# A change to a kernel

A Trainium2 kernel in raw Bass. Each change is traced through the code before it is run; then its result is given, and at the end why.

## The inputs

From the reference program:

~~~python
D_MODEL = 1024
BATCH = 1
SEQ = 256
DEPTH = 1
CHUNK = 64
N_ATTN_HEADS = 8
HEAD_DIM = 64
ATTN_WIDTH = N_ATTN_HEADS * HEAD_DIM
CONV_GROUPS = 8
CONV_WIDTH_CH = 512
CONV_K = 3
Q_BLOCK = 128
FFN_HIDDEN = int(math.ceil(8 * D_MODEL / 3 / 256) * 256)
RMS_EPS = 1e-6
_COLS = [ATTN_WIDTH, ATTN_WIDTH, ATTN_WIDTH, N_ATTN_HEADS,
         CONV_WIDTH_CH, CONV_WIDTH_CH, CONV_WIDTH_CH,
         D_MODEL, D_MODEL]
IN_COLS = sum(_COLS)
_SPLITS = list(np.cumsum(_COLS)[:-1])
MEM_LEN = 256
RET_HEADS = 4
RET_HEAD_DIM = 128
RET_WIDTH = RET_HEADS * RET_HEAD_DIM
DIFF_HEADS = 4
DIFF_HALF_DIM = 64
DIFF_V_DIM = 2 * DIFF_HALF_DIM
DIFF_WIDTH = DIFF_HEADS * DIFF_V_DIM
MIX_WIDTH = RET_WIDTH + DIFF_WIDTH
IN_COLS_2 = 4 * RET_WIDTH + 3 * DIFF_WIDTH
MEM_HEADS = 4
MEM_HEAD_DIM = D_MODEL // MEM_HEADS
D_FF = 2816
CHUNK_2 = 128
EPS = 1e-6
NEG_BIG = -1e30
_drawn_inputs = setup_inputs
def setup_inputs(seed=0):
    out = dict(first_inputs(seed))
    for name, value in second_inputs(seed + 1).items():
        if name != "x":
            out[name + "_2"] = value
    return out
def setup_inputs(seed=0):
    import zlib
    import numpy as np
    out = dict(_drawn_inputs(seed))
    spreads = {}
    factors = {'norm_ffn1_2': 8.0,
     'norm_mix_2': 4.164,
     'ret_norm_2': 8.0,
     'diff_q_norm_2': 8.0,
     'diff_k_norm_2': 8.0,
     'diff_norm_2': 64.0,
     'norm_mem_q_2': 8.0,
     'norm_mem_kv_2': 8.0,
     'mem_q_norm_2': 8.0,
     'mem_k_norm_2': 8.0,
     'norm_ffn2_2': 26.08,
     'norm_out_2': 8.384}
    for name, (base, spread) in spreads.items():
        noise = np.random.default_rng([zlib.crc32(name.encode()), seed]).standard_normal(out[name].shape)
        drawn = base * np.exp(spread * noise) if base else spread * noise
        out[name] = __import__('jax').numpy.asarray(drawn.astype(out[name].dtype))
    for name, factor in factors.items():
        out[name] = (out[name] * factor).astype(out[name].dtype)
    return out
~~~

## The kernel

This version passes the check below. Parts that the changes do not touch are left out, as marked.

~~~python
from contextlib import ExitStack
import concourse.bass as bass
from concourse import mybir
F32 = mybir.dt.float32
F32R = mybir.dt.float32r
ALU = mybir.AluOpType
ACT = mybir.ActivationFunctionType
AX = mybir.AxisListType.X
P = 128
T = 256
D = 1024
KD = D // P
HID = 2816
PAIRS = HID // (2 * P)
CH = 2048
RING = 3
EPS = 1e-6
LAM_INIT = 0.2
Q, K, V, GB, GC, HC, GATE_C, GATE_A = 0, 2, 4, 6, 8, 10, 12, 16
BR0, BR1, OUT1, MEMK = 20, 22, 24, 28
FFN = [32, 69, 128]
MEMV = 65
DQ, DK, RV, RQ, RK, DV, RG = 102, 104, 106, 108, 110, 112, 114
OUT2, MEMQ, OUTM = 116, 120, 124
CHUNKS = 161
FFN_CHUNKS = 3 * PAIRS
def upnum(c):
    n = c if c < BR0 else c - 4
    for b in FFN:
        if c >= b + FFN_CHUNKS:
            n -= PAIRS
    return n
UP_FFN = [28, 54, 102]
assert all(upnum(b) == u for b, u in zip(FFN, UP_FFN))
A_TOKX, A_F, A_LOGF, A_CUM = 0, 1, 2, 3
A_KMEM = [4, 5, 7, 8]
A_TOKM = 6
A_DIFF = [9, 11, 12, 13]
A_TOK2 = 10
A_MEAN = [14, 15]
A_VAR = [16, 17]
A_DOUT = [18, 19]
A_QMEM = [20, 21, 22, 23]
H_KMEM, H_DIFF, H_VAR, H_DOUT, H_QMEM = 0, 4, 8, 10, 12
G_MIX_PRE, G_MIX_POST, G_FFN_PRE, G_FFN_POST = 0, 8, 16, 24
G_FFN1, G_MIX2, G_MEMQ, G_MEMKV, G_FFN2, G_OUT = 32, 40, 48, 56, 64, 72
CONV, RETN, DIFN, MQN, MKN, DQN, DKN, LAMQ, LAMK, BF = 80, 92, 93, 94, 96, 98, 99, 100, 101, 102
C_ID, C_ONE, C_BD, C_TRI, C_CAUSAL, C_END = 0, 128, 256, 384, 640, 896
def build(nc, a, out):
    with ExitStack() as ctx:
        def sb(name, shape, dt=F32):
            return ctx.enter_context(nc.sbuf_tensor(name, shape, dt))
        def sem(name):
            return ctx.enter_context(nc.semaphore(name))
# ... lines 55 to 58 left out
        act_hi = sb("act_hi", [P, KD, T], F32R)
        act_lo = sb("act_lo", [P, KD, T], F32R)
        mix_hi = sb("mix_hi", [P, KD, T], F32R)
        mix_lo = sb("mix_lo", [P, KD, T], F32R)
        ffn_hi = sb("ffn_hi", [P, 2, T], F32R)
        ffn_lo = sb("ffn_lo", [P, 2, T], F32R)
        k_mem = sb("k_mem", [P, KD, T])
        v_mem = sb("v_mem", [P, 2, D])
        rs = sb("rs", [P, T])
# ... lines 68 to 91 left out
        small = sb("small", [P, 64])
# ... lines 93 to 108 left out
        g_s, silu, u_s, h_T = (gate[:, 2 * i:2 * i + 2, :] for i in range(4))
# ... lines 110 to 125 left out
        eps = eps_t[:, :]
# ... lines 127 to 129 left out
        bank = [ctx.enter_context(nc.psum_tensor(f"bank{i}", [P, 512], F32)) for i in range(8)]
        pair = [b[:, :].rearrange("p (a t) -> p a t", a=2) for b in bank]
        quad = [b[:, :].rearrange("p (a t) -> p a t", a=4) for b in bank]
        UP, SUM, AUX, ACC = 0, 2, 3, 4
# ... lines 134 to 136 left out
        hi_done, lo_done, used, up_free = sem("hi_done"), sem("lo_done"), sem("used"), sem("up_free")
# ... lines 138 to 155 left out
        ffn_hi_done, ffn_lo_done = sem("ffn_hi_done"), sem("ffn_lo_done")
# ... lines 157 to 165 left out
        def _(sp):
            def slot(c):
                return c % RING
            def free(c):
                if isinstance(c, int) and c < RING:
                    return
                sp.wait_ge(lo_done, c - RING + 1)
            def whole(c, w, col, place):
                free(c)
                sp.dma_start(stage[:, place, :].rearrange("p (k n) -> p k n", k=KD),
                             w.rearrange("(k p) n -> p k n", p=P)[:, :, bass.ds(col, 2 * P)]
                             ).then_inc(landed[place], 16)
            def rows(c, w, r, n, col, width, place):
                free(c)
                sp.dma_start(stage[:, place, :].rearrange("p (k n) -> p k n", k=n),
                             w[bass.ds(r, n * P), col:col + width].rearrange("(k p) n -> p k n", p=P)
                             ).then_inc(landed[place], 16)
            def wholes(c, w, col, n):
                for i in range(n):
                    whole(c + i, w, col + 256 * i, slot(c + i))
            def feed_forward(base, w_g, g_col, w_u, u_col, w_d):
                whole(base, w_g, g_col, slot(base))
                whole(base + 1, w_u, u_col, slot(base + 1))
                with sp.Fori(0, PAIRS - 1) as t:
                    c = base + 2 + t * 3
                    whole(c, w_g, t * 256 + (g_col + 256), slot(base + 2))
                    rows(c + 1, w_d, t * 256, 2, 0, D, slot(base + 3))
                    whole(c + 2, w_u, t * 256 + (u_col + 256), slot(base + 4))
                last = base + FFN_CHUNKS - 1
                rows(last, w_d, (PAIRS - 1) * 256, 2, 0, D, slot(last))
            sp.dma_start(natural, a["x"][0].rearrange("(t p) d -> p t d", p=P)).then_inc(x_landed, 16)
            wholes(Q, w_in, 0, 6)
            wholes(GB, w_in, 1544, 14)
            for i in range(4):
                rows(BR0 + i, a["w_branch"][0, i // 2], 0, 4, 512 * (i % 2), 512, slot(BR0 + i))
            wholes(OUT1, a["w_out"][0], 0, 4)
# ... lines 202 to 211 left out
            for b in range(4):
                sp.wait_ge(nat_done, b + 1)
                sp.dma_start(out[0, P * (b // 2):P * (b // 2) + P, 512 * (b % 2):512 * (b % 2) + 512],
                             natural[:, b // 2, 512 * (b % 2):512 * (b % 2) + 512]).then_inc(stored, 16)
            sp.wait_ge(stored, 64)
        @block.tensor
        def _(pe):
            def three(dst, w, lo_w, x, lo_x, first, last, group=True):
                pe.matmul(dst, w, x, start=first, stop=False, skip_group_check=not group)
                pe.matmul(dst, w, lo_x, start=False, stop=False, skip_group_check=not group)
                return pe.matmul(dst, lo_w, x, start=False, stop=last, skip_group_check=not group)
            def up_bank(c, u):
                pe.wait_ge(lo_done, c + 1)
                if not isinstance(u, int) or u >= 2:
                    pe.wait_ge(up_free, u - 1)
            def up(c, hi, lo, ready=None, base=0, u=None, place=None, bank_no=None):
                u = upnum(c) if u is None else u
                place = c % RING if place is None else place
                dst = pair[UP + (u % 2 if bank_no is None else bank_no)]
                up_bank(c, u)
                wh = w_hi[:, place, :].rearrange("p (k n) -> p k n", k=KD)
                wl = w_lo[:, place, :].rearrange("p (k n) -> p k n", k=KD)
                for m in range(2):
                    for k in range(KD):
                        if m == 0 and ready is not None:
                            pe.wait_ge(ready, base + k + 1)
                        mm = three(dst[:, m, :], wh[:, k, m * P:m * P + P], wl[:, k, m * P:m * P + P],
                                   hi[:, k, :], lo[:, k, :], k == 0, k == KD - 1)
                mm.then_inc(used, 1)
            def up_tok(c, hi, lo):
                u, place = upnum(c), c % RING
                up_bank(c, u)
                wh = w_hi[:, place, :].rearrange("p (k n) -> p k n", k=KD)
                wl = w_lo[:, place, :].rearrange("p (k n) -> p k n", k=KD)
                for t in range(2):
                    for k in range(KD):
                        xs = slice(t * P, t * P + P)
                        mm = three(pair[UP + u % 2][:, t, :], hi[:, k, xs], lo[:, k, xs],
                                   wh[:, k, :], wl[:, k, :], k == 0, k == KD - 1)
                mm.then_inc(used, 1)
            def sums(n):
                pe.wait_ge(sq_done, n + 1)
                if n:
                    pe.wait_ge(std_done, n)
                pe.matmul(bank[SUM][:, 0:T], ones, sq_acc[:, 0, :], start=True, stop=False)
                pe.matmul(bank[SUM][:, 0:T], ones, sq_acc[:, 1, :], start=False, stop=True).then_inc(sum_done, 1)
            def aux(n):
                if n:
                    pe.wait_ge(aux_free, n)
            def turn_rs(n, which, norm):
                pe.wait_ge(rs_done, norm + 1)
                aux(n)
                pe.transpose(bank[AUX][:, 0:P], which[:, 0:P], ident)
                pe.transpose(bank[AUX][:, P:2 * P], which[:, P:T], ident).then_inc(aux_done, 1)
            def head_norm(n, j, mat, both):
                pe.wait_ge(hsq_done, j + 1)
                aux(n)
                if both:
                    pe.matmul(bank[AUX][:, 0:T], mat, h_sq[:, 0, :], start=True, stop=False)
                    mm = pe.matmul(bank[AUX][:, 0:T], mat, h_sq[:, 1, :], start=False, stop=True)
                else:
                    mm = pe.matmul(bank[AUX][:, :], mat, h_sq[:, :, :], start=True, stop=True)
                mm.then_inc(aux_done, 1)
            def logits(g, first, bias):
                qt, b = g // 4, g % 4
                nk = P * (qt + 1)
                if qt:
                    pe.wait_ge(lg_free, first + g - 3)
                for par_ in range(2):
                    dst = pair[ACC + b][:, par_, 0:nk]
                    mm = pe.matmul(dst, q_pad[:, par_, b, qt * P:qt * P + P], k_T[:, b, 0:nk],
                                   start=True, stop=not bias)
                    if bias:
                        mm = pe.matmul(dst, sel[:, 2 * b + par_, :], negc[:, 0:nk], start=False, stop=True)
                mm.then_inc(lg_done, 1)
            def ffn_chunk(c, base, f, i, first, place):
                pe.wait_ge(lo_done, c + 1)
                pe.wait_ge(ffn_lo_done, i + (f * PAIRS + 1))
                wh = w_hi[:, place, :].rearrange("p (k n) -> p k n", k=2)
                wl = w_lo[:, place, :].rearrange("p (k n) -> p k n", k=2)
                last = first == "last"
                for m in range(KD):
                    for k in range(2):
                        ms = slice(m * P, m * P + P)
                        mm = three(pair[ACC + m // 2][:, m % 2, :], wh[:, k, ms], wl[:, k, ms], ffn_hi[:, k, :],
                                   ffn_lo[:, k, :], first == "first" and k == 0 and m % 2 == 0, last and k == 1,
                                   group=False)
                    if last and m % 2 and m < KD - 1:
                        mm.then_inc(down_done, 1)
                mm.then_inc(used, 1)
            def feed_forward(f, prep, norm, extra=None):
                base, u0 = FFN[f], UP_FFN[f]
                up(base, act_hi, act_lo, act_lo_done, 8 * prep)
                if extra is not None:
                    extra()
                up(base + 1, act_hi, act_lo)
                sums(norm)
                s = [(base + 2 + j) % RING for j in range(3)]
                def body(t, first):
                    c = base + 2 + t * 3
                    up(c, act_hi, act_lo, u=u0 + 2 + t * 2, place=s[0], bank_no=0)
                    ffn_chunk(c + 1, base, f, t, first, s[1])
                    up(c + 2, act_hi, act_lo, u=u0 + 3 + t * 2, place=s[2], bank_no=1)
                body(0, "first")
                with pe.Fori(1, PAIRS - 1) as t:
                    body(t, "")
                ffn_chunk(base + FFN_CHUNKS - 1, base, f, PAIRS - 1, "last", (base + FFN_CHUNKS - 1) % RING)
            pe.wait_ge(const_landed, 16)
            pe.wait_ge(zeroed, 1)
            pe.wait_ge(par_landed, 16 * 24)
            pe.transpose(bank[SUM][:, 0:P], par_rows[:, :], ident).then_inc(par_turned, 1)
            pe.wait_ge(x_landed, 16)
            for b in range(4):
# ... lines 325 to 374 left out
            def turn_probs(e, tile, src, maps, e0):
                pe.wait_ge(p_done, tile + 1)
                if e >= 4 + e0:
                    pe.wait_ge(tp_free, e - 3)
                for i in range(4):
                    mm = pe.transpose(quad[ACC + (e - e0) % 4][:, i, :], src(maps + i), ident)
                mm.then_inc(tp_done, 1)
# ... lines 382 to 513 left out
            def mem_scores(h):
                pe.wait_ge(hn_done, H_QMEM + h + 1)
                if h >= 2:
                    pe.wait_ge(exp_done, 4 + h - 1)
                for t in range(2):
                    for i in range(2):
                        mm = pe.matmul(pair[ACC][:, t, :] if h % 2 == 0 else pair[ACC + 1][:, t, :],
                                       mem_T[:, 2 * h + i, t * P:t * P + P], k_mem[:, 2 * h + i, :],
                                       start=i == 0, stop=i == 1)
                mm.then_inc(lg_done, 1)
            def mem_turn(h):
                pe.wait_ge(p_done, 4 + h + 1)
                for k in range(2):
                    for t in range(2):
                        mm = pe.transpose(pair[ACC + 2][:, k, t * P:t * P + P],
                                          p_mem[:, 2 * h + t, k * P:k * P + P], ident)
                mm.then_inc(tp_done, 1)
            def mem_values(h):
                pe.wait_ge(tp_free, 9 + h + 1)
                if h:
                    pe.wait_ge(mixlo_done, 16 + 2 * h)
                for e in range(2):
                    for k in range(2):
                        d0 = (2 * h + e) * P
                        mm = pe.matmul(pair[ACC + 3][:, e, :], v_mem[:, k, d0:d0 + P], p_memT[:, h % 2, k, :],
                                       start=k == 0, stop=k == 1)
                mm.then_inc(pv_done, 1)
# ... lines 541 to 571 left out
        def _(act):
            copy, table_exp = ACT.Copy, ACT.Exp
            def hi(c, place=None):
                place = c % RING if place is None else place
                if isinstance(c, int):
                    act.wait_ge(landed[place], 16 * (c // RING + 1))
                    if c >= RING:
                        act.wait_ge(used, c - RING + 1)
                    act.activation(w_hi[:, place, :], stage[:, place, :], copy).then_inc(hi_done, 1)
            def hi_in_loop(t, first):
                place = first % RING
                act.wait_ge(landed[place], t * 16 + 16 * (first // RING + 1))
                act.wait_ge(used, t * 3 + (first - RING + 1))
                act.activation(w_hi[:, place, :], stage[:, place, :], copy).then_inc(hi_done, 1)
            def gained(col, pairs_done, after):
                for b in range(KD):
                    act.wait_ge(x_done, pairs_done + b // 2 + 1)
                    if b == 0 and after:
                        act.wait_ge(used, after)
                    act.activation(act_hi[:, b, :], x_T[:, b, :], copy,
                                   scale=par[:, col + b:col + b + 1]).then_inc(act_hi_done, 1)
            def deviation(n):
                act.wait_ge(sum_done, n + 1)
                if n:
                    act.wait_ge(rs_done, n)
                act.activation(std[:, :], bank[SUM][:, 0:T], ACT.Sqrt, bias=eps, scale=1.0 / D).then_inc(std_done, 1)
            def head_deviation(n, j, width, both):
                act.wait_ge(aux_done, n + 1)
                if j:
                    act.wait_ge(hn_done, j)
                to, of = (h_std[:, 0, :], bank[AUX][:, 0:T]) if both else (h_std[:, :, :], pair[AUX])
                act.activation(to, of, ACT.Sqrt, bias=eps, scale=1.0 / width).then_inc(aux_free, 1)
            def exps(tile, L, nk):
                act.wait_ge(max_done, tile + 1)
                o = 8 * (tile % 2)
                for m in range(8):
                    e = act.activation(L[:, m, 0:nk], L[:, m, 0:nk], table_exp, bias=nmax[:, o + m:o + m + 1],
                                       accum_out=psum_[:, o + m:o + m + 1])
                e.then_inc(exp_done, 1)
            def feed_forward(f):
                base, u0 = FFN[f], UP_FFN[f]
                def hidden(t, i):
                    act.wait_ge(up_free, t * 2 + (u0 + 2 * i + 1))
                    act.activation(silu, g_s, ACT.Silu).then_inc(silu_done, 1)
                def hidden_hi(t, i, after):
                    act.wait_ge(h_done, t + (f * PAIRS + i + 1))
                    if after is not None:
                        act.wait_ge(used, after)
                    act.activation(ffn_hi[:, :, :], h_T, copy).then_inc(ffn_hi_done, 1)
                def body(t):
                    hi_in_loop(t, base + 4)
                    hidden(t, 1)
                    hi_in_loop(t, base + 5)
                    if not (isinstance(t, int) and base + 6 + 3 * t >= CHUNKS):
                        hi_in_loop(t, base + 6)
                    hidden_hi(t, 1, t * 3 + (base + 4))
                hidden(0, 0)
                hidden_hi(0, 0, None if f == 0 else FFN[f - 1] + FFN_CHUNKS)
                with act.Fori(0, PAIRS - 2) as t:
                    body(t)
                body(PAIRS - 2)
            act.dma_start(const[:, :], a["consts"][:, 0:C_END]).then_inc(const_landed, 16)
            act.wait_ge(zeroed, 1)
            def rows(r, n, src, cols=P, at=0):
                act.dma_start(par_rows[r:r + n, at:at + cols], src).then_inc(par_landed, 16)
            for r, name in ((G_MIX_PRE, "norm_mix_pre"), (G_MIX_POST, "norm_mix_post"), (G_FFN_PRE, "norm_ffn_pre"),
                            (G_FFN_POST, "norm_ffn_post"), (G_FFN1, "norm_ffn1_2"), (G_MIX2, "norm_mix_2"),
# ... lines 639 to 662 left out
            act.wait_ge(wf_landed, 16)
            act.activation(wf_hi[:, :, 0:8], wf[:, :, :], copy).then_inc(wf_hi_done, 1)
            act.wait_ge(lam_done, 1)
            act.activation(lam_e, bank[SUM][:, 0:2], table_exp).then_inc(lamx_done, 1)
# ... lines 667 to 682 left out
            def conv_hi(b):
                act.wait_ge(y_done, b + 1)
                if b == 0:
                    act.wait_ge(aux_done, A_F + 1)
                act.activation(mix_hi[:, b, :], y_T[:, b % 2, :], copy).then_inc(mixhi_done, 1)
            def keep_probs(e, to):
                act.wait_ge(tp_done, e + 1)
                act.activation(to, quad[ACC + (e if e < 6 else e - 6) % 4], copy).then_inc(tp_free, 1)
# ... lines 691 to 710 left out
            for b in range(4):
                act.wait_ge(pv_done, b + 1)
                act.activation(mix_hi[0:64, 4 + b, :], pair[ACC + b][0:64, 0, :], copy)
                act.activation(mix_hi[64:P, 4 + b, :], pair[ACC + b][64:P, 1, :], copy).then_inc(mixhi_done, 1)
            hi(21)
            for i in range(8):
# ... lines 717 to 721 left out
            hi(24)
            act.wait_ge(used, GATE_A + 4)
            for i in range(4):
                if i == 2:
                    hi(25)
                act.wait_ge(merged, i + 1)
                act.activation(act_hi[:, 2 * i:2 * i + 2, :], gate_c[:, 2 * i:2 * i + 2, :], copy).then_inc(act_hi_done, 2)
            hi(26)
            hi(27)
            hi(28)
            for b in range(KD):
                act.wait_ge(memt_done, b // 2 + 1)
                if b == 0:
                    act.wait_ge(used, BR1 + 2)
                act.activation(mix_hi[:, b, :], mem_T[:, b, :], copy,
                               scale=par[:, G_MEMKV + b:G_MEMKV + b + 1]).then_inc(mem_hi_done, 1)
# ... lines 738 to 743 left out
            head_deviation(A_KMEM[0], H_KMEM, T, True)
            gained(G_FFN_PRE, 4, OUT1 + 4)
            hi(33)
            head_deviation(A_KMEM[1], H_KMEM + 1, T, True)
            hi(34)
            head_deviation(A_KMEM[2], H_KMEM + 2, T, True)
            hi(35)
            head_deviation(A_KMEM[3], H_KMEM + 3, T, True)
            deviation(3)
            feed_forward(0)
            hi(66)
            hi(67)
            deviation(4)
            hi(68)
            gained(G_FFN1, 8, FFN[0] + FFN_CHUNKS)
            hi(69)
            hi(70)
            hi(71)
            hi(72)
            deviation(5)
            feed_forward(1)
            hi(103)
            gained(G_MIX2, 12, FFN[1] + FFN_CHUNKS)
            hi(104)
            hi(105)
            deviation(6)
            hi(106)
            for j in range(4):
                hi(107 + j)
# ... lines 773 to 785 left out
            for i in range(2):
                act.wait_ge(up_free, upnum(RG + i) + 1)
                act.activation(rg_s[:, 2 * i:2 * i + 2, :], rg_s[:, 2 * i:2 * i + 2, :], ACT.Silu).then_inc(rg_done, 1)
            for b in range(2):
                head_deviation(A_VAR[b], H_VAR + b, P, False)
            for b in range(2):
                head_deviation(A_DOUT[b], H_DOUT + b, P, False)
            for b in range(4):
                src = ret_o if b < 2 else diff_o
                act.wait_ge(y_done, 4 + b + 1)
                if b == 0:
                    act.wait_ge(used, MEMV + 4)
                i = 2 * (b % 2)
                act.activation(mix_hi[:, 2 * b:2 * b + 2, :], src[:, i:i + 2, :], copy).then_inc(mixhi_done, 2)
            for c in range(118, 122):
                hi(c)
# ... lines 802 to 807 left out
            def mem_exps(h):
                act.wait_ge(max_done, 4 + h + 1)
                for t in range(2):
                    i = 2 * h + t
                    e = act.activation(p_mem[:, i, :], pair[ACC + h % 2][:, t, :], table_exp, bias=nmax[:, i:i + 1],
                                       scale=1.0 / 16, accum_out=psum_[:, i:i + 1])
                e.then_inc(exp_done, 1)
            def mem_out(h):
                act.wait_ge(tp_done, 9 + h + 1)
                act.activation(p_memT[:, h % 2, :, :], pair[ACC + 2], copy).then_inc(tp_free, 1)
            def mem_hi(h):
                act.wait_ge(pv_done, 5 + h + 1)
                if h == 0:
                    act.wait_ge(used, OUT2 + 4)
                act.activation(mix_hi[:, 2 * h:2 * h + 2, :], pair[ACC + 3], copy).then_inc(mixhi_done, 2)
            head_deviation(A_QMEM[0], H_QMEM, T, True)
            hi(126)
# ... lines 825 to 837 left out
            mem_out(3)
            mem_hi(3)
            for c in range(127, 130):
                hi(c)
            gained(G_FFN2, 20, MEMQ + 4)
            hi(130)
            hi(131)
            deviation(8)
            feed_forward(2)
            deviation(9)
            for b in range(4):
                act.wait_ge(res_turned, b + 1)
                act.activation(natural[:, b // 2, 512 * (b % 2):512 * (b % 2) + 512], bank[ACC + b][:, :], copy
                               ).then_inc(nat_done, 1)
        @block.vector
        def _(dve):
            steps = [0]
            def then(ins):
                steps[0] += 1
                ins.then_inc(dve_step, 1)
                dve.wait_ge(dve_step, steps[0])
            def over(r, n=2, p=slice(0, P)):
                return r[p, None, :].to_broadcast([p.stop - p.start, n, T])
            def lo(c):
                place = c % RING
                dve.wait_ge(hi_done, c + 1)
                dve.tensor_tensor(w_lo[:, place, :], stage[:, place, :], w_hi[:, place, :].bitcast(F32),
                                  ALU.subtract).then_inc(lo_done, 1)
            def lo_in_loop(t, first):
                place = first % RING
                dve.wait_ge(hi_done, t * 3 + (first + 1))
                dve.tensor_tensor(w_lo[:, place, :], stage[:, place, :], w_hi[:, place, :].bitcast(F32),
                                  ALU.subtract).then_inc(lo_done, 1)
            def gained(col, prep, blocks=range(KD)):
                for b in blocks:
                    dve.wait_ge(act_hi_done, 8 * prep + b + 1)
                    dve.scalar_tensor_tensor(act_lo[:, b, :], x_T[:, b, :], par[:, col + b:col + b + 1],
                                             act_hi[:, b, :].bitcast(F32), ALU.mult, ALU.subtract
                                             ).then_inc(act_lo_done, 1)
            def factor(n, to):
                dve.wait_ge(std_done, n + 1)
                dve.reciprocal(to[:, :], std[:, :]).then_inc(rs_done, 1)
                dve.wait_ge(rs_done, n + 1)
            def result(c):
                dve.wait_ge(used, c + 1)
                return pair[UP + upnum(c) % 2]
            def scaled(c, to, r):
                dve.tensor_tensor(to, result(c), over(r), ALU.mult).then_inc(up_free, 1)
            def scaled_tok(c, to, r):
                src = result(c)
                dve.tensor_scalar(to[0], src[:, 0, :], r[:, 0:1], None, ALU.mult)
                dve.tensor_scalar(to[1], src[:, 1, :], r[:, 1:2], None, ALU.mult).then_inc(up_free, 1)
            def keep_tok(n, to):
                dve.wait_ge(aux_done, n + 1)
                dve.tensor_copy(to[:, :], bank[AUX][:, 0:2 * P:P]).then_inc(aux_free, 1)
                dve.wait_ge(aux_free, n + 1)
            def head_norm(n, j, both, apply):
                dve.wait_ge(aux_free, n + 1)
                r = h_std[:, 0, :] if both else h_std[:, :, :]
                then(dve.reciprocal(r, r))
                apply(r).then_inc(hn_done, 1)
            def softmax_max(tile, L, nk):
                o = 8 * (tile % 2)
                dve.wait_ge(dve_step, steps[0])
                dve.tensor_reduce(nmax[:, o:o + 8], L[:, :, 0:nk], AX, ALU.max, negate=True).then_inc(max_done, 1)
            def inverse_sums(tile):
                o = 8 * (tile % 2)
                dve.wait_ge(exp_done, tile + 1)
                then(dve.reciprocal(prec[:, o:o + 8], psum_[:, o:o + 8]))
                return o
            def read_scores(g, first):
                qt, b = g // 4, g % 4
                nk = P * (qt + 1)
                L = L1 if qt else L0
                dve.wait_ge(lg_done, first + g + 1)
                for i in range(2):
                    m = 2 * b + i
# ... lines 915 to 921 left out
                ins.then_inc(lg_free, 1)
                dve.wait_ge(lg_free, first + g + 1)
            def feed_forward(f):
                base, u0 = FFN[f], UP_FFN[f]
                def gate_part(t, i):
                    dve.wait_ge(used, t * 3 + (base + (2 + 3 * (i - 1) if i else 0) + 1))
                    dve.tensor_tensor(g_s, pair[UP], over(rs), ALU.mult).then_inc(up_free, 1)
                def up_part(t, i):
                    n = f * PAIRS + i + 1
                    dve.wait_ge(used, t * 3 + (base + (4 + 3 * (i - 1) if i else 1) + 1))
                    dve.tensor_tensor(u_s, pair[UP + 1], over(rs), ALU.mult).then_inc(up_free, 1)
                    dve.wait_ge(up_free, t * 2 + (u0 + 2 * i + 2))
                    dve.wait_ge(silu_done, t + n)
                    dve.tensor_tensor(h_T, u_s, silu, ALU.mult).then_inc(h_done, 1)
                    dve.wait_ge(ffn_hi_done, t + n)
                    dve.tensor_tensor(ffn_lo[:, :, :], h_T, ffn_hi[:, :, :].bitcast(F32), ALU.subtract
                                      ).then_inc(ffn_lo_done, 1)
                def body(t):
                    lo_in_loop(t, base + 4)
                    gate_part(t, 1)
                    lo_in_loop(t, base + 5)
                    if not (isinstance(t, int) and base + 6 + 3 * t >= CHUNKS):
                        lo_in_loop(t, base + 6)
                    up_part(t, 1)
                gate_part(0, 0)
                up_part(0, 0)
                with dve.Fori(0, PAIRS - 2) as t:
                    body(t)
                body(PAIRS - 2)
            def down_ready(f, p):
                if p < 3:
                    dve.wait_ge(down_done, 3 * f + p + 1)
                else:
                    dve.wait_ge(used, FFN[f] + FFN_CHUNKS)
                return pair[ACC + p]
            def post_pair(p, col, count):
                for b in (2 * p, 2 * p + 1):
                    ins = dve.scalar_tensor_tensor(m_T[:, b, :], m_T[:, b, :], par[:, col + b:col + b + 1],
                                                   rs_post[:, :], ALU.mult, ALU.mult)
                then(ins)
                dve.tensor_tensor(x_T[:, 2 * p:2 * p + 2, :], x_T[:, 2 * p:2 * p + 2, :], m_T[:, 2 * p:2 * p + 2, :],
                                  ALU.add).then_inc(x_done, 1)
                dve.wait_ge(x_done, count + p + 1)
# ... lines 965 to 989 left out
            def query(c):
                src, b = result(c), 2 * (c - Q)
                dve.scalar_tensor_tensor(q_pad[0:64, 0, b:b + 2, :], src[0:64, :, :], 0.125, over(rs, p=slice(0, 64)),
                                         ALU.mult, ALU.mult)
                dve.scalar_tensor_tensor(q_pad[64:P, 1, b:b + 2, :], src[64:P, :, :], 0.125, over(rs, p=slice(64, P)),
                                         ALU.mult, ALU.mult).then_inc(up_free, 1)
# ... lines 996 to 1041 left out
            def normal(tile, L, nk):
                o = inverse_sums(tile)
                dve.tensor_tensor(L[:, :, 0:nk], L[:, :, 0:nk], prec[:, o:o + 8, None].to_broadcast([P, 8, nk]), ALU.mult
                                  ).then_inc(p_done, 1)
            def conv(b):
                dve.wait_ge(z_done, b // 2 + 1)
                if b >= 2:
                    dve.wait_ge(mixhi_done, b - 1)
                y = y_T[:, b % 2, :]
                for j in range(3):
                    w = par[:, CONV + 4 * j + b:CONV + 4 * j + b + 1]
                    if j == 0:
                        then(dve.tensor_scalar(y, z_T[:, b, 0:T], w, None, ALU.mult))
                    else:
                        then(dve.scalar_tensor_tensor(y, z_T[:, b, j:j + T], w, y, ALU.mult, ALU.add))
                dve.tensor_tensor(y, y, gb_T[:, b, :], ALU.mult).then_inc(y_done, 1)
            def conv_lo(b):
                dve.wait_ge(mixhi_done, b + 1)
                dve.tensor_tensor(mix_lo[:, b, :], y_T[:, b % 2, :], mix_hi[:, b, :].bitcast(F32), ALU.subtract
                                  ).then_inc(mixlo_done, 1)
# ... lines 1062 to 1116 left out
            def out1(p):
                dve.tensor_copy(m_T[:, 2 * p:2 * p + 2, :], result(OUT1 + p)).then_inc(up_free, 1)
# ... lines 1119 to 1126 left out
            for b in range(KD):
                dve.wait_ge(mem_hi_done, b + 1)
                dve.scalar_tensor_tensor(mix_lo[:, b, :], mem_T[:, b, :], par[:, G_MEMKV + b:G_MEMKV + b + 1],
                                         mix_hi[:, b, :].bitcast(F32), ALU.mult, ALU.subtract).then_inc(mem_lo_done, 1)
            out1(2)
            factor(1, rs_mem)
# ... lines 1133 to 1135 left out
            def key_raw(j):
                scaled(MEMK + j, raw_k[:, 2 * j:2 * j + 2, :], rs_mem)
            def key(j):
                def apply(r):
                    for i in range(2):
                        ins = dve.scalar_tensor_tensor(k_mem[:, 2 * j + i, :], raw_k[:, 2 * j + i, :],
                                                       par[:, MKN + i:MKN + i + 1], r, ALU.mult, ALU.mult)
                    return ins
                head_norm(A_KMEM[j], H_KMEM + j, True, apply)
# ... lines 1145 to 1157 left out
            lo(33)
            key(1)
            keep_tok(A_TOKM, tok_mem)
            key_raw(3)
            lo(34)
            key(2)
            lo(35)
            key(3)
            factor(3, rs)
            feed_forward(0)
            def memory_values(j):
                scaled_tok(MEMV + j, [v_mem[:, t, 256 * j:256 * j + 256] for t in range(2)], tok_mem)
            for p in range(4):
                src = down_ready(0, p)
                dve.tensor_copy(m_T[:, 2 * p:2 * p + 2, :], src).then_inc(m_done, 1)
            lo(66)
            memory_values(0)
            lo(67)
            factor(4, rs_post)
            for p in range(2):
                post_pair(p, G_FFN_POST, 8)
            memory_values(1)
# ... lines 1180 to 1183 left out
            memory_values(2)
            gained(G_FFN1, 3, range(4, 8))
            lo(69)
            lo(70)
            memory_values(3)
            lo(71)
            lo(72)
            factor(5, rs)
            feed_forward(1)
            def half_residual(f, count):
                for p in range(4):
                    src = down_ready(f, p)
                    xs = x_T[:, 2 * p:2 * p + 2, :]
                    dve.scalar_tensor_tensor(xs, src, 0.5, xs, ALU.mult, ALU.add).then_inc(x_done, 1)
                    dve.wait_ge(x_done, count + p + 1)
            lo(103)
            half_residual(1, 12)
            gained(G_MIX2, 4)
            lo(104)
            lo(105)
            factor(6, rs)
            def diff_raw(j):
                scaled(DQ + j, raw[:, 2 * j:2 * j + 2, :], rs)
            def diff_qk(j):
                def apply(r):
                    s = slice(2 * (j % 2), 2 * (j % 2) + 2)
                    src = raw[:, 2 * j:2 * j + 2, :]
                    if j >= 2:
                        return dve.scalar_tensor_tensor(k_T[:, s, :], src, par[:, DKN:DKN + 1], r, ALU.mult, ALU.mult)
                    for p, i in ((slice(0, 64), 0), (slice(64, P), 1)):
                        ins = dve.scalar_tensor_tensor(q_pad[p, i, s, :], src[p], par[p, DQN:DQN + 1], r[p],
                                                       ALU.mult, ALU.mult)
                    return ins
                head_norm(A_DIFF[j], H_DIFF + j, False, apply)
# ... lines 1218 to 1247 left out
            def difference(tile, L, nk):
                o = inverse_sums(tile)
                odd = prec[:, o + 1:o + 8:2]
                then(dve.tensor_scalar(odd, odd, lam, None, ALU.mult))
                then(dve.tensor_tensor(L[:, :, 0:nk], L[:, :, 0:nk], prec[:, o:o + 8, None].to_broadcast([P, 8, nk]), ALU.mult))
                dve.tensor_tensor(L[:, 0:8:2, 0:nk], L[:, 0:8:2, 0:nk], L[:, 1:8:2, 0:nk], ALU.add).then_inc(p_done, 1)
# ... lines 1254 to 1301 left out
            def residual(c, p, count):
                xs = x_T[:, 2 * p:2 * p + 2, :]
                dve.tensor_tensor(xs, result(c), xs, ALU.add).then_inc(x_done, 1)
                dve.wait_ge(x_done, count + p + 1)
                dve.sem_inc(up_free, 1)
# ... lines 1307 to 1313 left out
            def mem_raw(j):
                scaled(MEMQ + j, raw[:, 2 * j:2 * j + 2, :], rs)
            def mem_query(j):
                def apply(r):
                    for i in range(2):
                        ins = dve.scalar_tensor_tensor(mem_T[:, 2 * j + i, :], raw[:, 2 * j + i, :],
                                                       par[:, MQN + i:MQN + i + 1], r, ALU.mult, ALU.mult)
                    return ins
                head_norm(A_QMEM[j], H_QMEM + j, True, apply)
            def mem_max(h):
                dve.wait_ge(lg_done, 16 + h + 1)
                then(dve.tensor_reduce(nmax[:, 2 * h:2 * h + 2], pair[ACC + h % 2], AX, ALU.max, negate=True))
                dve.tensor_scalar(nmax[:, 2 * h:2 * h + 2], nmax[:, 2 * h:2 * h + 2], 1.0 / 16, None, ALU.mult
                                  ).then_inc(max_done, 1)
            def mem_normal(h):
                dve.wait_ge(exp_done, 4 + h + 1)
                s = slice(2 * h, 2 * h + 2)
                then(dve.reciprocal(prec[:, s], psum_[:, s]))
                dve.tensor_tensor(p_mem[:, s, :], p_mem[:, s, :], prec[:, s, None].to_broadcast([P, 2, T]), ALU.mult
                                  ).then_inc(p_done, 1)
            def mem_lo(h):
                s = slice(2 * h, 2 * h + 2)
                dve.wait_ge(mixhi_done, 16 + 2 * h + 2)
                dve.tensor_tensor(mix_lo[:, s, :], pair[ACC + 3], mix_hi[:, s, :].bitcast(F32), ALU.subtract
                                  ).then_inc(mixlo_done, 2)
# ... lines 1339 to 1361 left out
            for j in range(4):
                if j < 3:
                    lo(127 + j)
                residual(OUTM + j, j, 20)
            gained(G_FFN2, 6)
            lo(130)
            lo(131)
            factor(8, rs)
            feed_forward(2)
            half_residual(2, 24)
            factor(9, rs)
            for b in range(KD):
                dve.scalar_tensor_tensor(m_T[:, b, :], x_T[:, b, :], par[:, G_OUT + b:G_OUT + b + 1], rs[:, :],
                                         ALU.mult, ALU.mult).then_inc(res_done, 1)
        @block.gpsimd
        def _(pool):
            steps = [0]
            def then(ins):
                steps[0] += 1
                ins.then_inc(pool_step, 1)
                pool.wait_ge(pool_step, steps[0])
# ... lines 1383 to 1397 left out
            def head_squares(src, before):
                if before is not None:
                    pool.wait_ge(aux_done, before + 1)
                pool.tensor_tensor(h_sq[:, :, :], src, src, ALU.mult).then_inc(hsq_done, 1)
            pool.memset(par_rows[:, :], 0.0).then_inc(zeroed, 1)
            pool.memset(small[:, :], 0.0).then_inc(zeroed, 1)
            pool.memset(wf_hi.bitcast(F32), 0.0).then_inc(zeroed, 1)
            pool.memset(wf_lo.bitcast(F32), 0.0).then_inc(zeroed, 1)
# ... lines 1406 to 1459 left out
def kernel(**inputs):
# ... lines 1461 to 1465 left out
    for name, value in {**inputs, "consts": constants()}.items():
        v = np.ascontiguousarray(value)
        arrays[f"in_{name}"] = v
        args[name] = nc.dram_tensor(f"in_{name}", v.shape, mybir.dt.from_np(v.dtype), kind="ExternalInput").ap()
    out = nc.dram_tensor("out_dram", (1, T, D), F32, kind="ExternalOutput").ap()
# ... lines 1471 to 1474 left out
~~~

## The check

Each version is built for the chip and then run in the instruction-level simulator with its race detector on. The run must end, and the outputs must be finite and agree with the reference within bounds. A version can fail by a data race, a semaphore race, a deadlock, NaN or inf, wrong values, a read of memory that it has not written, or a refusal by the build. The simulator fills memory that was never written with NaN and refuses most reads of bytes that still belong to an earlier tile.

## Change 1, to the kernel above

~~~diff
--- before.py
+++ after.py
@@ -186,13 +186,16 @@
             def feed_forward(base, w_g, g_col, w_u, u_col, w_d):
                 whole(base, w_g, g_col, slot(base))
                 whole(base + 1, w_u, u_col, slot(base + 1))
-                with sp.Fori(0, PAIRS - 1) as t:
+                with sp.Fori(0, PAIRS - 2) as t:
                     c = base + 2 + t * 3
                     whole(c, w_g, t * 256 + (g_col + 256), slot(base + 2))
                     rows(c + 1, w_d, t * 256, 2, 0, D, slot(base + 3))
                     whole(c + 2, w_u, t * 256 + (u_col + 256), slot(base + 4))
                 last = base + FFN_CHUNKS - 1
-                rows(last, w_d, (PAIRS - 1) * 256, 2, 0, D, slot(last))
+                whole(last - 3, w_g, (PAIRS - 1) * 256 + g_col, slot(last - 3))
+                whole(last - 2, w_u, (PAIRS - 1) * 256 + u_col, slot(last - 2))
+                for i in range(2):
+                    rows(last - 1 + i, w_d, (PAIRS - 2 + i) * 256, 2, 0, D, slot(last - 1 + i))
             sp.dma_start(natural, a["x"][0].rearrange("(t p) d -> p t d", p=P)).then_inc(x_landed, 16)
             wholes(Q, w_in, 0, 6)
             wholes(GB, w_in, 1544, 14)
@@ -290,11 +293,12 @@
                 wh = w_hi[:, place, :].rearrange("p (k n) -> p k n", k=2)
                 wl = w_lo[:, place, :].rearrange("p (k n) -> p k n", k=2)
                 last = first == "last"
+                hid_hi, hid_lo = (act_hi, act_lo) if last else (ffn_hi, ffn_lo)
                 for m in range(KD):
                     for k in range(2):
                         ms = slice(m * P, m * P + P)
-                        mm = three(pair[ACC + m // 2][:, m % 2, :], wh[:, k, ms], wl[:, k, ms], ffn_hi[:, k, :],
-                                   ffn_lo[:, k, :], first == "first" and k == 0 and m % 2 == 0, last and k == 1,
+                        mm = three(pair[ACC + m // 2][:, m % 2, :], wh[:, k, ms], wl[:, k, ms], hid_hi[:, k, :],
+                                   hid_lo[:, k, :], first == "first" and k == 0 and m % 2 == 0, last and k == 1,
                                    group=False)
                     if last and m % 2 and m < KD - 1:
                         mm.then_inc(down_done, 1)
@@ -304,8 +308,8 @@
                 up(base, act_hi, act_lo, act_lo_done, 8 * prep)
                 if extra is not None:
                     extra()
+                sums(norm)
                 up(base + 1, act_hi, act_lo)
-                sums(norm)
                 s = [(base + 2 + j) % RING for j in range(3)]
                 def body(t, first):
                     c = base + 2 + t * 3
@@ -313,8 +317,13 @@
                     ffn_chunk(c + 1, base, f, t, first, s[1])
                     up(c + 2, act_hi, act_lo, u=u0 + 3 + t * 2, place=s[2], bank_no=1)
                 body(0, "first")
-                with pe.Fori(1, PAIRS - 1) as t:
+                with pe.Fori(1, PAIRS - 2) as t:
                     body(t, "")
+                t = PAIRS - 2
+                c = base + 2 + t * 3
+                up(c, act_hi, act_lo, u=u0 + 2 + t * 2, bank_no=0)
+                up(c + 1, act_hi, act_lo, u=u0 + 3 + t * 2, bank_no=1)
+                ffn_chunk(c + 2, base, f, t, "", (c + 2) % RING)
                 ffn_chunk(base + FFN_CHUNKS - 1, base, f, PAIRS - 1, "last", (base + FFN_CHUNKS - 1) % RING)
             pe.wait_ge(const_landed, 16)
             pe.wait_ge(zeroed, 1)
@@ -590,6 +599,8 @@
                         act.wait_ge(used, after)
                     act.activation(act_hi[:, b, :], x_T[:, b, :], copy,
                                    scale=par[:, col + b:col + b + 1]).then_inc(act_hi_done, 1)
+            def warm(function):
+                act.activation(small[:, 6:7], eps, function)
             def deviation(n):
                 act.wait_ge(sum_done, n + 1)
                 if n:
@@ -613,23 +624,26 @@
                 def hidden(t, i):
                     act.wait_ge(up_free, t * 2 + (u0 + 2 * i + 1))
                     act.activation(silu, g_s, ACT.Silu).then_inc(silu_done, 1)
-                def hidden_hi(t, i, after):
+                def hidden_hi(t, i, after, to):
                     act.wait_ge(h_done, t + (f * PAIRS + i + 1))
                     if after is not None:
                         act.wait_ge(used, after)
-                    act.activation(ffn_hi[:, :, :], h_T, copy).then_inc(ffn_hi_done, 1)
-                def body(t):
+                    act.activation(to, h_T, copy).then_inc(ffn_hi_done, 1)
+                hidden(0, 0)
+                hidden_hi(0, 0, None if f == 0 else FFN[f - 1] + FFN_CHUNKS, ffn_hi[:, :, :])
+                with act.Fori(0, PAIRS - 2) as t:
                     hi_in_loop(t, base + 4)
                     hidden(t, 1)
                     hi_in_loop(t, base + 5)
-                    if not (isinstance(t, int) and base + 6 + 3 * t >= CHUNKS):
-                        hi_in_loop(t, base + 6)
-                    hidden_hi(t, 1, t * 3 + (base + 4))
-                hidden(0, 0)
-                hidden_hi(0, 0, None if f == 0 else FFN[f - 1] + FFN_CHUNKS)
-                with act.Fori(0, PAIRS - 2) as t:
-                    body(t)
-                body(PAIRS - 2)
+                    hi_in_loop(t, base + 6)
+                    hidden_hi(t, 1, t * 3 + (base + 4), ffn_hi[:, :, :])
+                last = base + FFN_CHUNKS - 1
+                hi(last - 1)
+                hidden(PAIRS - 2, 1)
+                hi(last)
+                hidden_hi(PAIRS - 2, 1, last - 1, act_hi[:, 0:2, :])
+                if last + 1 < CHUNKS:
+                    hi(last + 1)
             act.dma_start(const[:, :], a["consts"][:, 0:C_END]).then_inc(const_landed, 16)
             act.wait_ge(zeroed, 1)
             def rows(r, n, src, cols=P, at=0):
@@ -747,11 +761,12 @@
             head_deviation(A_KMEM[1], H_KMEM + 1, T, True)
             hi(34)
             head_deviation(A_KMEM[2], H_KMEM + 2, T, True)
-            hi(35)
             head_deviation(A_KMEM[3], H_KMEM + 3, T, True)
             deviation(3)
+            warm(ACT.Silu)
+            hi(35)
             feed_forward(0)
-            hi(66)
+            warm(ACT.Sqrt)
             hi(67)
             deviation(4)
             hi(68)
@@ -759,10 +774,11 @@
             hi(69)
             hi(70)
             hi(71)
+            deviation(5)
+            warm(ACT.Silu)
             hi(72)
-            deviation(5)
             feed_forward(1)
-            hi(103)
+            warm(ACT.Sqrt)
             gained(G_MIX2, 12, FFN[1] + FFN_CHUNKS)
             hi(104)
             hi(105)
@@ -841,8 +857,9 @@
                 hi(c)
             gained(G_FFN2, 20, MEMQ + 4)
             hi(130)
+            deviation(8)
+            warm(ACT.Silu)
             hi(131)
-            deviation(8)
             feed_forward(2)
             deviation(9)
             for b in range(4):
@@ -926,28 +943,30 @@
                 def gate_part(t, i):
                     dve.wait_ge(used, t * 3 + (base + (2 + 3 * (i - 1) if i else 0) + 1))
                     dve.tensor_tensor(g_s, pair[UP], over(rs), ALU.mult).then_inc(up_free, 1)
-                def up_part(t, i):
+                def up_part(t, i, chunk, to=ffn_lo[:, :, :], of=ffn_hi[:, :, :]):
                     n = f * PAIRS + i + 1
-                    dve.wait_ge(used, t * 3 + (base + (4 + 3 * (i - 1) if i else 1) + 1))
+                    dve.wait_ge(used, t * 3 + (chunk + 1))
                     dve.tensor_tensor(u_s, pair[UP + 1], over(rs), ALU.mult).then_inc(up_free, 1)
                     dve.wait_ge(up_free, t * 2 + (u0 + 2 * i + 2))
                     dve.wait_ge(silu_done, t + n)
                     dve.tensor_tensor(h_T, u_s, silu, ALU.mult).then_inc(h_done, 1)
                     dve.wait_ge(ffn_hi_done, t + n)
-                    dve.tensor_tensor(ffn_lo[:, :, :], h_T, ffn_hi[:, :, :].bitcast(F32), ALU.subtract
-                                      ).then_inc(ffn_lo_done, 1)
-                def body(t):
+                    dve.tensor_tensor(to, h_T, of.bitcast(F32), ALU.subtract).then_inc(ffn_lo_done, 1)
+                gate_part(0, 0)
+                up_part(0, 0, base + 1)
+                with dve.Fori(0, PAIRS - 2) as t:
                     lo_in_loop(t, base + 4)
                     gate_part(t, 1)
                     lo_in_loop(t, base + 5)
-                    if not (isinstance(t, int) and base + 6 + 3 * t >= CHUNKS):
-                        lo_in_loop(t, base + 6)
-                    up_part(t, 1)
-                gate_part(0, 0)
-                up_part(0, 0)
-                with dve.Fori(0, PAIRS - 2) as t:
-                    body(t)
-                body(PAIRS - 2)
+                    lo_in_loop(t, base + 6)
+                    up_part(t, 1, base + 4)
+                last = base + FFN_CHUNKS - 1
+                lo(last - 1)
+                gate_part(PAIRS - 2, 1)
+                lo(last)
+                up_part(PAIRS - 2, 1, base + 3, act_lo[:, 0:2, :], act_hi[:, 0:2, :])
+                if last + 1 < CHUNKS:
+                    lo(last + 1)
             def down_ready(f, p):
                 if p < 3:
                     dve.wait_ge(down_done, 3 * f + p + 1)
@@ -1161,16 +1180,15 @@
             key_raw(3)
             lo(34)
             key(2)
-            lo(35)
             key(3)
             factor(3, rs)
+            lo(35)
             feed_forward(0)
             def memory_values(j):
                 scaled_tok(MEMV + j, [v_mem[:, t, 256 * j:256 * j + 256] for t in range(2)], tok_mem)
             for p in range(4):
                 src = down_ready(0, p)
                 dve.tensor_copy(m_T[:, 2 * p:2 * p + 2, :], src).then_inc(m_done, 1)
-            lo(66)
             memory_values(0)
             lo(67)
             factor(4, rs_post)
@@ -1187,8 +1205,8 @@
             lo(70)
             memory_values(3)
             lo(71)
+            factor(5, rs)
             lo(72)
-            factor(5, rs)
             feed_forward(1)
             def half_residual(f, count):
                 for p in range(4):
@@ -1196,7 +1214,6 @@
                     xs = x_T[:, 2 * p:2 * p + 2, :]
                     dve.scalar_tensor_tensor(xs, src, 0.5, xs, ALU.mult, ALU.add).then_inc(x_done, 1)
                     dve.wait_ge(x_done, count + p + 1)
-            lo(103)
             half_residual(1, 12)
             gained(G_MIX2, 4)
             lo(104)
@@ -1365,8 +1382,8 @@
                 residual(OUTM + j, j, 20)
             gained(G_FFN2, 6)
             lo(130)
+            factor(8, rs)
             lo(131)
-            factor(8, rs)
             feed_forward(2)
             half_residual(2, 24)
             factor(9, rs)
~~~

### Trace

1. The diff, hunk by hunk.
 - SP `feed_forward`: the loop shrinks to `PAIRS - 2` trips. The tail loads w_g, w_u, w_d, w_d into `stage`, `landed`.
 - PE `ffn_chunk`: the "last" chunk reads `act_hi`/`act_lo` in place of `ffn_hi`/`ffn_lo`.
 - PE `feed_forward`: `sums(norm)` moves before `up(base + 1)`. The loop is shorter, with a four-chunk tail.
 - ACT `warm`: writes `small[:, 6:7]`, reads `eps`.
 - ACT `feed_forward`: the last pair is peeled, its hidden tile goes to `act_hi[:, 0:2, :]`, and `hi(last + 1)` is guarded by CHUNKS.
 - ACT main line: `hi(35)`, `hi(72)`, `hi(131)` move after the deviations; `hi(66)` and `hi(103)` are removed; warms are added.
 - DVE `feed_forward`: the same peel, with the last low part going to `act_lo[:, 0:2, :]`.
 - DVE main line: `lo(35)`, `lo(72)`, `lo(131)` move after `factor`; `lo(66)` and `lo(103)` are removed.

2. SP chunk numbering. PAIRS = 2816/256 = 11, so FFN_CHUNKS = 33. For base 32 the head loads 32 and 33. Nine trips load 34 to 60, with t = 8 loading 58, 59, 60 (w_g pair 9, w_d pair 8, w_u pair 9). Then last = 64: 61 is w_g pair 10, 62 is w_u pair 10, 63 is w_d pair 9, 64 is w_d pair 10. All 33 chunks are present, and every pair's offset, before `g_col` or `u_col` is added, stays inside 2816. This closes.

3. PE order. `body(0)`, then t = 1 to 8, consume 34 to 60. At t = 9, c = 61: `up(61)` has u = u0+20 on bank 0, `up(62)` has u0+21 on bank 1, then `ffn_chunk(63, i=9)` and `ffn_chunk(64, i=10, "last")`. This matches SP. `up_free >= u0+19` is gate 9 freed from bank 0, and u0+20 is up 9 freed from bank 1. Default places c % 3 agree with `slot`. This closes.

4. Can the last hidden tile overwrite `act_hi` while an up projection reads it? `hidden_hi(PAIRS - 2, 1, last - 1, act_hi[:, 0:2, :])` waits `used >= 63`, so chunks 0 to 62 are done, including `up(62)`, the last reader. DVE writes `act_lo` only after `ffn_hi_done`, which follows that wait. PE reads both after `ffn_lo_done >= 11 + 11f`. The next `gained` waits `used >= FFN[f] + FFN_CHUNKS`, so the last chunk has read them by then. This closes.

5. DVE tail counts for base 32. `gate_part(9, 1)` waits used >= 27+32+2+1 = 62, so chunk 61 is done. `up_part(9, 1, base + 3, ...)` waits 27+35+1 = 63, so chunk 62 is done. Both are right.

6. `sums` before `up(base + 1)`. For f = 1, ACT now runs `hi(71)`, `deviation(5)`, `hi(72)`. `deviation(5)` needs PE's `sums(5)`, which follows `up(69)`; that needs `lo(69)`. Chunk 72 is not needed for it. No cycle comes from the move itself.

7. `warm` writes a [128,1] column from `eps`. Apart from the printed memset, the views of `small` are defined in left-out lines, so ownership of column 6 cannot be settled here. Activations with fp32 SBUF operands are legal.

8. Which chunks get a high part on ACT around f = 0? Before the call the last is `hi(35)`. The loop starts at `hi_in_loop(t, base + 4)`: t = 0 does 36, 37, 38; t = 8 does 60, 61, 62. Then `hi(last - 1)` = 63, `hi(last)` = 64, `hi(last + 1)` = 65. The old code did 36 to 65 in ten bodies and then `hi(66)`. After the change the next call after `warm(ACT.Sqrt)` is `hi(67)`. Does anything else do chunk 66? The new tail ends at 65, and no added line names 66. It is skipped.
 The same on DVE: the tail ends with `lo(65)`, then the copies to `m_T`, `memory_values(0)`, and `lo(67)`.

9. The effect on counters. After `hi(65)`, hi_done = 66. `hi(67)` waits `used >= 65` and `landed[1]`, which can hold, and raises hi_done to 67. DVE's `lo(67)` waits `hi_done >= 68`. So it needs `hi(68)`, which is behind `deviation(4)`, which needs `sums(4)` on PE. PE's order between `up_tok(66)` and `sums(4)` is in left-out lines. If `up_tok(66)` comes first, it waits `lo_done >= 67` while lo_done is 66, and the cycle PE, ACT, DVE closes there. Otherwise `hi(68)` brings hi_done to 68, `lo(67)` passes, and every later `lo(c)` needs `hi(c + 1)`.

10. Can that one-step lag last through to the end? Take it to f = 1, the most lenient case. The ACT calls through `hi(72)` number 73 less one, so hi_done = 72. ACT then enters `feed_forward(1)`, whose first instruction is `hidden(0, 0)`: `act.wait_ge(up_free, t * 2 + (u0 + 2 * i + 1))`, that is up_free >= 55 with u0 = 54. The increment to 55 is `gate_part(0, 0)` on DVE. On DVE the order is `lo(71)`, `factor(5, rs)`, `lo(72)`, `feed_forward(1)`. `lo(72)` waits `hi_done >= 73`. The 73rd increment is `hi_in_loop(0, 73)`, after `hidden(0, 0)` on ACT. So ACT waits for DVE and DVE waits for ACT, both in program order. No schedule escapes this cycle, since only ACT's high-part calls increment hi_done in the printed code. The removed `hi(103)`/`lo(103)` would repeat the defect later.

11. Is something else met first? If step 9's lenient branch holds, SP issues chunk 69 into stage slot 0 after `lo_done >= 67`, reached by `lo(67)`. Nothing waited on `landed[0]` for chunk 66, as `hi(66)` was that wait. Two DMAs then write slot 0 and raise the same semaphore without a wait on `landed[0]` for chunk 66 between. The Trainium skill's DMA page says that two DMAs through one queue are not ordered and warns against two in flight on one semaphore. A race report is therefore possible before the hang, but it depends on the unseen PE order. In that branch `up_tok(66)` would also use slot 0's stale chunk 63 weights: finite wrong data, with no output reached.

12. Weighing. The peeled tail, the reuse of `act_hi`, and the moved sums are consistent. The missing pair `hi(66)`/`lo(66)` leaves hi_done one short, and the run cannot get past the start of the second feed-forward, and perhaps not past `lo(67)`. The hang is certain on every schedule. A DMA or semaphore race on slot 0 is possible earlier. The forecast is a deadlock.

Verdict before the run: it deadlocks (chance of passing: 3 in 100).

### Result

The version deadlocked.

~~~text
DeadlockException: Deadlock detected!
simulate(): machine quiescent with 18 timeline(s) still parked — deadlock:
  core 0 I-172: parked on SemWait { wait: SyncWait { sync_type: semaphore, id: 110, ant_name: Some("lo_done"), wait_mode: sem_ge_imm, wait_value: Some(68), wait_reg: None }, receive_overhead_ns: 0 }
  core 0 I-2884: parked on SemWait { wait: SyncWait { sync_type: semaphore, id: 110, ant_name: Some("lo_done"), wait_mode: sem_ge_imm, wait_value: Some(68), wait_reg: None }, receive_overhead_ns: 12 }
  core 0 I-6184: parked on SemWait { wait: SyncWait { sync_type: semaphore, id: 117, ant_name: Some("x_done"), wait_mode: sem_ge_imm, wait_value: Some(11), wait_reg: None }, receive_overhead_ns: 8 }
  core 0 I-7089: parked on SemWait { wait: SyncWait { sync_type: semaphore, id: 109, ant_name: Some("hi_done"), wait_mode: sem_ge_imm, wait_value: Some(69), wait_reg: None }, receive_overhead_ns: 7 }
[cut]
~~~

## Trying a fix

Steps 8 and 9 found it: chunk 66 is skipped. The message fits step 9's second branch: DVE's `lo(68)` waits `hi_done` 69, SP and PE `lo_done` 68, ACT `x_done` 11. The list is cut. Both peeled tails need `last + 2`, restoring 66 and 103.

~~~diff
--- before.py
+++ after.py
@@ -643,6 +643,6 @@
                 hi(last)
                 hidden_hi(PAIRS - 2, 1, last - 1, act_hi[:, 0:2, :])
-                if last + 1 < CHUNKS:
-                    hi(last + 1)
+                for c in range(last + 1, min(last + 3, CHUNKS)):
+                    hi(c)
             act.dma_start(const[:, :], a["consts"][:, 0:C_END]).then_inc(const_landed, 16)
             act.wait_ge(zeroed, 1)
@@ -966,6 +966,6 @@
                 lo(last)
                 up_part(PAIRS - 2, 1, base + 3, act_lo[:, 0:2, :], act_hi[:, 0:2, :])
-                if last + 1 < CHUNKS:
-                    lo(last + 1)
+                for c in range(last + 1, min(last + 3, CHUNKS)):
+                    lo(c)
             def down_ready(f, p):
                 if p < 3:
~~~

The tails now convert 65 and 66, then 102 and 103, and nothing past 160, so the counts agree again. `hi(66)` needs `used` 64, reached by chunk 63, which needs none of the later DVE copies; moving `lo(66)` ahead of them makes no cycle. The new risk is what the hang hid: the second and third feed-forwards, and `small` column 6 against left-out lines. The printed waits there close, so a pass is likely. Chance of passing: 89 in 100.

The patched version passed the check.

The run confirms that with chunks 66 and 103 restored the version passes; it was not run on a chip. The two hunks ran only together, so neither is proven alone. The patch cures the fault and keeps the change; it puts `lo(66)` ahead of the `m_T` copies. By the same count the main lines before `hi(67)` and `lo(67)` should also serve, with 103 likewise. Naming SP and PE as the `lo_done` waiters rests partly on left-out lines.

## Why change 1 failed

The rule is the code's: the nth increment of `hi_done` or `lo_done` stands for chunk n - 1, so each engine must handle every chunk once, in order. Before the change the last `body` ended at chunk 65, and the explicit calls for 66 followed without a gap.

With 66 skipped, the counts stay one short, and each later `lo(c)` passes only after `hi(c + 1)`. For `lo(67)` that is `hi(68)`, which ACT reaches. For `lo(68)` it is `hi(69)`, which the printed ACT lines place after `gained(G_FFN1, 8, ...)`. There b = 4 needs the third `post_pair` on DVE, likely behind `lo(68)` in left-out lines. ACT and DVE wait on each other, and the rest follows.

The missing 103 is the same omission one feed-forward later. A chip would hang too (not run); the Trainium skill's page on debugging hangs names unsatisfiable semaphore waits as a cause.

The trace in hindsight. Step 8 decided it: chunk 66 gets no `hi` or `lo`. Step 10 is false in placing the cycle: "ACT then enters `feed_forward(1)`" never happens; ACT stops earlier, in `gained`, with DVE at `lo(68)`.

Step 9 rested on left-out PE order. The result settles it: `lo(67)` passed, so its second branch ran. Step 11's slot-0 race was not reported; chunk 69 was likely issued, since SP likely waits at 70. The patched version waits for chunk 66 through `hi(66)`, so lacks that doubt. Step 7's `small` column rested on left-out lines; the patched version keeps `warm` and passes.

To carry over. When a loop's last trip is peeled and its look-ahead work trimmed, list every chunk number each engine still handles up to the next explicit call, because one skipped call shifts all later counted waits.
